# A change to a kernel

A Trainium2 kernel in raw Bass. Each change is traced through the code before it is run; then its result is given, and at the end why.

## The inputs

From the reference program:

~~~python
D_MODEL = 1024
BATCH = 1
SEQ = 256
DEPTH = 2
GROUP_WIDTH = D_MODEL // 4
HEAD_DIM = 64
N_FOX_HEADS = GROUP_WIDTH // HEAD_DIM
N_DIL_HEADS = GROUP_WIDTH // HEAD_DIM
N_DIFF_HEADS = GROUP_WIDTH // HEAD_DIM
DIFF_HALF = HEAD_DIM // 2
S5_CH = 16
S5_GROUPS = GROUP_WIDTH // S5_CH
S5_STATE = 64
BLOCK = 128
DIL_PAIRS = ((128, 1), (512, 4), (2048, 16))
REL_BUCKETS = 32
REL_MAX_EXACT = REL_BUCKETS // 2
REL_MAX_DIST = 2048
N_KEYS = 128
N_EXPERTS = N_KEYS * N_KEYS
PEER_HEADS = 8
PEER_TOPK = 16
PEER_QDIM = 256
PEER_CHUNK = 128
RMS_EPS = 1e-6
SPLIT_SIZES = [GROUP_WIDTH, GROUP_WIDTH, GROUP_WIDTH, N_FOX_HEADS,
               GROUP_WIDTH, GROUP_WIDTH, GROUP_WIDTH,
               GROUP_WIDTH, GROUP_WIDTH, GROUP_WIDTH,
               GROUP_WIDTH]
SPLIT_POINTS = [int(v) for v in np.cumsum(SPLIT_SIZES)[:-1]]
IN_WIDTH = int(sum(SPLIT_SIZES))
kernel_name = "hybrid_fox_dilated_diff_s5_peer"
~~~

The reference program's inputs, by name, type and shape:

~~~text
x: float32 [1, 256, 1024]
w_in: float32 [2, 1024, 2564]
b_forget: float32 [2, 4]
w_out: float32 [2, 1024, 1024]
norm_mix: float32 [2, 1024]
norm_ffn: float32 [2, 1024]
fox_q_norm: float32 [2, 64]
fox_k_norm: float32 [2, 64]
dil_q_norm: float32 [2, 64]
dil_k_norm: float32 [2, 64]
diff_q_norm: float32 [2, 32]
diff_k_norm: float32 [2, 32]
diff_lambda: float32 [2, 4, 32]
diff_out_norm: float32 [2, 64]
rel_bias: float32 [32, 8]
s5_a_re: float32 [2, 16, 64]
s5_a_im: float32 [2, 16, 64]
s5_log_dt: float32 [2, 16]
s5_b_re: float32 [2, 16, 64, 16]
s5_b_im: float32 [2, 16, 64, 16]
s5_c_re: float32 [2, 16, 16, 64]
s5_c_im: float32 [2, 16, 16, 64]
s5_d: float32 [2, 16, 16]
s5_glu_w: float32 [2, 256, 256]
s5_glu_b: float32 [2, 256]
peer_wq: float32 [2, 1024, 2048]
peer_keys: float32 [2, 8, 2, 128, 128]
peer_u: float32 [2, 16384, 1024]
peer_v: float32 [2, 16384, 1024]
~~~

## The kernel

This version passes the check below. Parts that the changes do not touch are left out, as marked.

~~~python
import math
from contextlib import ExitStack
import numpy as np
import concourse.bass as bass
from concourse import mybir
ALU = mybir.AluOpType
ACT = mybir.ActivationFunctionType
AX = mybir.AxisListType.X
F32 = mybir.dt.float32
U32 = mybir.dt.uint32
P = 128
D = 1024
SEQ = 256
NB = SEQ // P
DEPTH = 2
KC = D // P
GW = D // 4
HD = 64
NH = GW // HD
DH = HD // 2
S5_G, S5_C, S5_N = 16, 16, 64
NJ = S5_G * S5_N // P
BUCKETS, MAX_EXACT, MAX_DIST = 32, 16, 2048
NK = 128
NE = NK * NK
PH, TOPK = 8, 16
HP = 2 * PH
SLOTS = PH * TOPK
EPS = 1e-6
NEG = -1.0e30
RING_G = 4
RING = 2 * RING_G
PASSES = DEPTH * NB
HALVES = SLOTS // RING_G
IN_SPLIT = [GW, GW, GW, NH, GW, GW, GW, GW, GW, GW, GW]
IN_ORDER = [0, 4, 7, 10, 3, 1, 5, 8, 2, 6, 9]
IN_W = sum(IN_SPLIT)
SU, FF = 3 * GW, 4 * GW
ZQ_W = FF + NH
KV_W = IN_W - ZQ_W
KEYS, VALS = 0, 3 * GW
BANK_CUTS = [0, 512, 1024, 1412, 1796, 2180, IN_W]
WIN_SLOTS = 6
R_FQ, R_FK, R_DQ, R_DK = 0, 64, 128, 192
R_CQ, R_CK = 256, 288
R_CO = 320
R_BF = 384
R_LAM = 388
R_LC = 516
R_SD = 520
R_GB = 776
R_W = 1032
C_ID, C_TRI, C_ONE, C_MASK = 0, 128, 256, 384
C_TAU = 512
C_HM2, C_HM4 = 640, 642
C_IOTA = 646
C_W = 662
S_AR, S_AI, S_DT = 0, 8, 16
S_BR, S_BI = 24, 24 + NJ * S5_C
S_CR = S_BI + NJ * S5_C
S_CI = S_CR + GW
S_W = S_CI + GW
TWO_PI = 2.0 * math.pi
PI_A = 6.28125
PI_B = 0.0019340515136718750
PI_C = TWO_PI - PI_A - PI_B
ROUND = 12582912.0
def bc(ap, axis, n):
    dims = [list(d) for d in ap.ap]
    dims.insert(axis, [0, n])
    return bass.AP(ap.tensor, ap.offset, dims)
def rep(ap, n):
    return bass.AP(ap.tensor, ap.offset, [list(ap.ap[0]), [0, n]])
class Order:
    def __init__(self, eng, sem):
        self.eng, self.sem, self.n = eng, sem, 0
    def __call__(self, ins):
        ins.then_inc(self.sem, 1)
        self.n += 1
        self.eng.wait_ge(self.sem, self.n)
    def free(self, ins):
        ins.then_inc(self.sem, 1)
        self.n += 1
    def join(self):
        self.eng.wait_ge(self.sem, self.n)
def plan_steps():
    project = [[f"project {k}", f"project {k + 1}"] for k in range(0, KC, 2)]
    s5 = [["s5 in", "qk sums", "bu"], ["qk scale"], ["keys 0", "s5 turn back"]]
    attention = [["logits 0", "s5 scan"], ["keys 1"], ["weights 0", "logits 1"], ["s5 turn on 0", "heads 0", "keys 2"],
                 ["weights 1", "logits 2"], ["s5 turn on 1", "heads 1"], ["weights 2", "logits 3"], ["heads 2", "s5 out"],
                 ["weights 3"], ["heads 3", "s5 gate", "mixed"]]
    search = [["out 0"], ["out 1"], ["norm 1", "rows 1"], ["query 0"], ["score 0", "query 1"], ["score 1", "query 2"],
              ["pairs 0"], ["ids 0"], ["score 2", "query 3"], ["score 3"], ["pairs 1"], ["ids 1"]]
    mix = [["norm 0", "rows 0"]] + project + s5 + attention + search
    assert len(mix) <= HALVES
    plan = []
    def do(groups, n):
        for group in groups:
            for name in group:
                word = name.rsplit(" ", 1)
                if word[-1].isdigit():
                    plan.append((word[0], n, int(word[1])))
                else:
                    plan.append((name, n, 0))
    k = 1 + len(project)
    out = mix.index(["out 0"]) + 1
    do(mix[:1] + [["phases 0", "tables 0", "phases 1"]] + mix[1:k] + [["turned 0"]] + mix[k:k + 1] + [["lines"]]
       + mix[k + 1:out] + [["tables 1"]] + mix[out:out + 2] + [["turned 1"]] + mix[out + 2:], 0)
    for n in range(PASSES):
        left = list(mix) if n + 1 < PASSES else []
        for i in range(HALVES):
            plan.append(("dots", n, i))
            if i == 0 and n:
                plan.append(("gathered", n - 1, 0))
            plan.append(("weigh", n, i))
            late = not (left and left[0][0].startswith("norm"))
            if not late:
                plan.append(("rows of v", n, i))
            do(left[:1], n + 1)
            left = left[1:]
            if late:
                plan.append(("rows of v", n, i))
    plan.append(("gathered", PASSES - 1, 0))
    return plan
def trunk(nc, x_in, w_in, w_out, row_in, gain_mix, gain_ffn, s5_in, glu_w, peer_wq, keys_t, table_u, table_v,
          rel_bias, const_in, bucket_in, out):
    ctx = ExitStack()
    with ctx:
        def sb(name, shape, dt=F32):
            return ctx.enter_context(nc.sbuf_tensor(name, shape, dt))
        def sem(name):
            return ctx.enter_context(nc.semaphore(name))
        ring_u = sb("ring_u", [P, RING, D])
        ring_v = sb("ring_v", [P, RING, D])
        W = sb("W", [P, 16384])
        x = sb("x", [P, NB, D])
        h = sb("h", [P, NB, D])
        hT = sb("hT", [P, KC, P])
        zq = sb("zq", [P, ZQ_W])
        zkv = sb("zkv", [P, NB, KV_W])
        bias = sb("bias", [P, 2 * NH, SEQ])
        cst = sb("cst", [P, C_W])
        row = sb("row", [P, R_W])
        s5t = sb("s5t", [P, 3072])
        glu = sb("glu", [P, 2, GW])
        small = sb("small", [P, 768])
        mags = sb("mags", [P, DEPTH, NJ])
        zero = sb("zero", [P, P])
        ids = sb("ids", [P, NB, SLOTS], U32)
        gates = sb("gates", [P, NB, SLOTS])
        dots = sb("dots", [P, RING])
        acts = sb("acts", [P, RING])
        weights = sb("weights", [P, RING])
        diag = sb("diag", [P, RING, P])
        junk = sb("junk", [P, D], mybir.dt.bfloat16)
        win = W[:, 0:WIN_SLOTS * IN_W].rearrange("p (k n) -> p k n", n=IN_W)
        wout_v = W[:, 8192:16384].rearrange("p (k n) -> p k n", k=KC)
        wq_v = [W[:, 8192 + 4096 * i:12288 + 4096 * i].rearrange("p (k n) -> p k n", k=KC) for i in range(2)]
        T = W[:, 0:8192]
        ident, tri = cst[:, C_ID:C_ID + P], cst[:, C_TRI:C_TRI + P]
        triones = cst[:, C_TRI:C_TRI + 2 * P]
        ones, causal = cst[:, C_ONE:C_ONE + P], cst[:, C_MASK:C_MASK + P]
        hm2, hm4 = cst[:, C_HM2:C_HM2 + 2], cst[:, C_HM4:C_HM4 + 4]
        mixed = h
        def by(ap, n):
            return ap.rearrange("p (n k) -> p n k", k=n)
        cosT, sinT = by(s5t[:, 0:1024], P), by(s5t[:, 1024:2048], P)
        bT = by(s5t[:, 2048:2560], P)
# ... lines 169 to 173 left out
        kT = T[:, 3072:3584].rearrange("p (i k) -> p i k", k=SEQ)
        ybuf, sbuf, gT = T[:, 3584:3840], T[:, 3840:4096], T[:, 1024:1280]
        s5a, s5b, s5c, s5d = [by(T[:, 4096 + 1024 * i:5120 + 1024 * i], P) for i in range(4)]
        sq = T[:, 4096:5632]
        gain_m = [zkv[:, b, 0:D] for b in range(NB)]
        gain_f = T[:, 4096:5120]
        kts, qts = by(T[:, 0:2048], NK), by(T[:, 2048:4096], P)
        hit = T[:, 6272:7296].rearrange("p (n k a) -> p n k a", k=TOPK, a=TOPK)
        sc2, cand = by(T[:, 4096:4608], NK), by(T[:, 6272:7296], 2 * P)
        v16, i16f, best = by(T[:, 4736:4992], TOPK), by(T[:, 4992:5248], TOPK), by(T[:, 5248:5376], TOPK)
        posf, idf = T[:, 5376:5504], [T[:, 5504:5632], T[:, 5632:5760]]
        i16, pos = by(T[:, 5760:6016].bitcast(U32), TOPK), by(T[:, 6016:6144].bitcast(U32), TOPK)
        posd = T[:, 6144:6272].bitcast(U32)
        ps = ctx.enter_context(nc.psum_tensor("ps", [P, 8, 512], F32))
        toep = nc.dram_tensor("toep", [2 * NH, P, 512], F32, kind="Internal").ap()
        s5_dram = nc.dram_tensor("s5_dram", [DEPTH - 1, P, 3072], F32, kind="Internal").ap()
        once_in, bias_in, toep_out = sem("once_in"), sem("bias_in"), sem("toep_out")
        s5_in_done = [sem(f"s5_in_{n}") for n in range(DEPTH)]
        toep_ready, toep_ps, toep_copied, zero_set = sem("toep_ready"), sem("toep_ps"), sem("toep_copied"), sem("zero_set")
        s5_tabled, s5_out, out_stored = sem("s5_tabled"), sem("s5_out"), sem("out_stored")
        u_in = [sem(f"u_in{i}") for i in range(RING)]
        v_in = [sem(f"v_in{i}") for i in range(RING)]
        dots_done, gelu_done, weights_done, diag_ready, v_used = (
            sem("dots_done"), sem("gelu_done"), sem("weights_done"), sem("diag_ready"), sem("v_used"))
        acc_ps, x_done = sem("acc_ps"), sem("x_done")
        dve_step, act_step = sem("dve_step"), sem("act_step")
        win_in = [sem(f"win_in{k}") for k in range(WIN_SLOTS)]
        wq_in = [sem(f"wq_in{k}") for k in range(2)]
        row_load, gain_load, s5_load, glu_load, ffn_load, wout_load, keys_load = (
            sem("row_load"), sem("gain_load"), sem("s5_load"), sem("glu_load"), sem("ffn_load"), sem("wout_load"),
            sem("keys_load"))
        sumsq, mean_inv, rstd, h_ready = sem("sumsq"), sem("mean_inv"), sem("rstd"), sem("h_ready")
        rows_ps, rows_dve, rows_act = sem("rows_ps"), sem("rows_dve"), sem("rows_act")
        chunk_used, z_ps, z_dve, z_act = sem("chunk_used"), sem("z_ps"), sem("z_dve"), sem("z_act")
        s5_exp, s5_ang, s5_sin, s5_bx, s5_bt_ps = sem("s5_exp"), sem("s5_ang"), sem("s5_sin"), sem("s5_bx"), sem("s5_bt_ps")
        lam_sum, lam_exp = sem("lam_sum"), sem("lam_exp")
        qk_inv, qk_rstd, qk_ready = sem("qk_inv"), sem("qk_rstd"), sem("qk_ready")
        f_bias, f_ln, f_ready = sem("f_bias"), sem("f_ln"), sem("f_ready")
        keys_ps, keys_ready = sem("keys_ps"), sem("keys_ready")
        logit_ps, logit_max, p_exp, p_ready = sem("logit_ps"), sem("logit_max"), sem("p_exp"), sem("p_ready")
        pT_ps, pT_ready, o_ps, o_used = sem("pT_ps"), sem("pT_ready"), sem("o_ps"), sem("o_used")
        co_inv, co_rstd = sem("co_inv"), sem("co_rstd")
        uT_ps, um_ready, bu_ps, bu_used = sem("uT_ps"), sem("um_ready"), sem("bu_ps"), sem("bu_used")
# ... lines 217 to 222 left out
        def keys_bank(g):
            return 6 if g else 2
        plan = plan_steps()
        def walk(steps):
            for name, n, i in plan:
                if name in steps:
                    steps[name](n, i)
# ... lines 230 to 232 left out
        line_sb = ring_u[:, 4:8, :].rearrange("p a (n k) -> p (a n) k", k=512)
        s5p = [ring_v[:, 0, 0:S_W], ring_v[:, 7, 0:S_W]]
        ang, turns = by(ring_v[:, 1, :], P), by(ring_v[:, 2, :], P)
        bsc = [ring_v[:, 3, :], ring_u[:, 1, :]]
        tables_at = [s5t[:, :], ring_v[:, 4:7, :].rearrange("p a n -> p (a n)")]
        block = ctx.enter_context(nc.Block())
        @block.sync
        def _(sp):
            sp.dma_start(cst[:, :], const_in).then_inc(once_in, 16)
            sp.dma_start(x[:, :, :], x_in.rearrange("(b p) d -> p b d", p=P)).then_inc(once_in, 16)
            sp.dma_start(line, bucket_in).then_inc(once_in, 16)
            sp.dma_start(tab, rel_bias).then_inc(once_in, 16)
            for i in range(DEPTH):
                sp.dma_start(s5p[i], s5_in[i]).then_inc(s5_in_done[i], 16)
            def load_chunk(n, k):
                sp.dma_start(win[:, k % WIN_SLOTS, :], w_in[n // NB, k * P:(k + 1) * P, :]).then_inc(win_in[k % WIN_SLOTS], 16)
            for n in range(PASSES):
                layer, b = n // NB, n % NB
                if n:
                    sp.wait_ge(o_ps, 4 * n)
                sp.dma_start(gain_m[b], gain_mix[layer].partition_broadcast(P)).then_inc(gain_load, 16)
                if n:
                    sp.wait_ge(ids_ready, 2 * n)
                if b == 0:
                    sp.dma_start(row[:, :], row_in[layer].partition_broadcast(P)).then_inc(row_load, 16)
                for k in range(WIN_SLOTS):
                    load_chunk(n, k)
                if b == 0:
                    if layer:
                        sp.wait_ge(s5_out, 16 * layer)
                        sp.dma_start(s5t[:, :], s5_dram[layer - 1]).then_inc(s5_load, 16)
                    sp.dma_start(glu[:, :, :], glu_w[layer].rearrange("(k p) n -> p k n", p=P)).then_inc(glu_load, 16)
                for k in range(WIN_SLOTS, KC):
                    sp.wait_ge(chunk_used, KC * n + k - WIN_SLOTS + 1)
                    load_chunk(n, k)
                sp.wait_ge(z_ps, 6 * n + 6)
                sp.dma_start(wout_v, w_out[layer].rearrange("(k p) n -> p k n", p=P)).then_inc(wout_load, 16)
                if n == 0:
                    sp.wait_ge(toep_copied, 2 * NH)
                    sp.dma_start(toep.rearrange("n p k -> p n k"), line_sb).then_inc(toep_out, 16)
                    sp.wait_ge(toep_out, 16)
                    for i in range(2 * NH):
                        skew = bass.AP(toep.tensor, i * P * 512 + P - 1, [[511, P], [1, SEQ]])
                        sp.dma_start(bias[:, i, :], skew).then_inc(bias_in, 16)
                sp.wait_ge(y_ps, n + 1)
                sp.dma_start(gain_f, gain_ffn[layer].partition_broadcast(P)).then_inc(ffn_load, 16)
                sp.wait_ge(mixed_ready, n + 1)
                sp.dma_start(kts, keys_t[layer]).then_inc(keys_load, 16)
                sp.wait_ge(wo_ps, 2 * n + 2)
                for i in range(4):
                    if n == 0 and i == 2:
                        sp.wait_ge(s5_tabled, 2)
                        sp.dma_start(s5_dram[0], tables_at[1]).then_inc(s5_out, 16)
                    if i >= 2:
                        sp.wait_ge(qT_ps, 4 * n + i - 1)
                    sp.dma_start(wq_v[i % 2], peer_wq[layer, :, i * 512:(i + 1) * 512].rearrange("(k p) n -> p k n", p=P))\
                        .then_inc(wq_in[i % 2], 16)
            for b in range(NB):
                sp.wait_ge(x_done, PASSES - NB + b + 1)
                sp.dma_start(out[b * P:(b + 1) * P, :], x[:, b, :]).then_inc(out_stored, 16)
            sp.wait_ge(out_stored, 16 * NB)
        @block.scalar
        def _(a):
            step = Order(a, act_step)
            def phases(_, n):
                a.wait_ge(s5_in_done[n], 16)
                a.activation(small[:, 16:24], s5p[n][:, S_DT:S_DT + NJ], ACT.Exp).then_inc(s5_exp, 1)
                a.wait_ge(s5_ang, 2 * n + 1)
                a.activation(mags[:, n, :], small[:, 24:32], ACT.Exp).then_inc(s5_exp, 1)
            def lines_out(n, i):
                for j in range(2 * NH):
                    a.wait_ge(toep_ps, j + 1)
                    a.activation(line_sb[:, j, :], ps[:, j % 2, :], ACT.Copy).then_inc(toep_copied, 1)
            def tables(_, n):
                sinT, cosT = by(tables_at[n][:, 1024:2048], P), by(tables_at[n][:, 0:1024], P)
                a.wait_ge(s5_ang, 2 * n + 2)
                a.activation(sinT, ang, ACT.Sin).then_inc(s5_sin, 1)
                a.activation(cosT, ang, ACT.Sin, scale=0.5).then_inc(s5_sin, 1)
            def norm(n, i):
                m, b = 2 * n + i, n % NB
                if i == 0:
                    if n >= NB:
                        a.wait_ge(x_done, n - NB + 1)
                    elif n == 0:
                        a.wait_ge(once_in, 64)
                else:
                    a.wait_ge(x_ready, n + 1)
                a.wait_ge(rows_ps, m) if m else None
                a.activation(h[:, b, :], x[:, b, :], ACT.Square, accum_out=small[:, 0:1]).then_inc(sumsq, 1)
                a.wait_ge(mean_inv, m + 1)
                a.activation(small[:, 8:9], small[:, 4:5], ACT.Sqrt).then_inc(rstd, 1)
            def rows(n, i):
                m = 2 * n + i
                a.wait_ge(rows_ps, m + 1)
                a.activation(hT[:, 4:8, :], by(ps[:, 3 + 2 * i, :], P), ACT.Copy).then_inc(rows_act, 1)
                if i == 0 and n % NB == 0:
                    a.wait_ge(lam_sum, n // NB + 1)
                    a.activation(small[:, 42:44], small[:, 40:42], ACT.Exp).then_inc(lam_exp, 1)
            def project(n, k):
                if k < KC - 1:
                    return
                b = n % NB
                for bank, dst in ((1, zq[:, 512:1024]), (3, zkv[:, b, 384:768]), (5, zkv[:, b, 1152:1536])):
                    a.wait_ge(z_ps, 6 * n + bank + 1)
                    c0, c1 = BANK_CUTS[bank:bank + 2]
                    a.activation(dst, ps[:, 2 + bank, 0:c1 - c0], ACT.Copy).then_inc(z_act, 1)
            def qk_sums(n, i):
                a.wait_ge(f_bias, n + 1)
                step(a.activation(small[:, 56:60], small[:, 48:52], ACT.Abs))
                step(a.activation(small[:, 56:60], small[:, 56:60], ACT.Exp, scale=-1.0))
                a.activation(small[:, 64:68], small[:, 56:60], ACT.Ln, bias=1.0).then_inc(f_ln, 1)
                a.wait_ge(qk_inv, n + 1)
                a.activation(small[:, 128:160], small[:, 96:128], ACT.Sqrt).then_inc(qk_rstd, 1)
            def logits(n, g):
                nk = P * (n % NB + 1)
                lg = ps[:, 2:4, :].rearrange("p c n -> p (c n)")
                a.wait_ge(logit_max, 4 * n + g + 1)
                for i in range(4):
                    a.activation(pbuf[:, i, 0:nk], lg[:, i * nk:(i + 1) * nk], ACT.Exp, bias=small[:, 72 + i:73 + i],
                                 accum_out=small[:, 80 + i:81 + i]).then_inc(p_exp, 1)
            def head_weights(n, g):
                tiles = (4 if g < 2 else 2) * (n % NB + 1)
                a.wait_ge(pT_ps, 4 * n + g + 1)
                for c in range(0, tiles, 4):
                    m = min(4, tiles - c)
                    ins = a.activation(pT[:, c:c + m, :], by(ps[:, 4 + c // 4, 0:m * P], P), ACT.Copy)
                    if c + m == tiles:
                        ins.then_inc(pT_ready, 1)
                    else:
                        step(ins)
            def heads(n, g):
                if g == 3:
                    a.wait_ge(co_inv, n + 1)
                    a.activation(small[:, 196:200], small[:, 192:196], ACT.Sqrt).then_inc(co_rstd, 1)
            def s5_output(n, i):
                a.wait_ge(y_ready, n + 1)
                a.activation(ybuf, ybuf, ACT.Gelu_apprx_tanh).then_inc(g_ready, 1)
            def mix_end(n, i):
                a.wait_ge(glu_sum, n + 1)
                a.activation(sbuf, sbuf, ACT.Sigmoid).then_inc(glu_sig, 1)
            def out_rows(n, i):
                if i == 0:
                    a.wait_ge(mT_ps, n + 1)
                    a.activation(hT[:, 4:8, :], by(ps[:, 5, :], P), ACT.Copy).then_inc(mT_act, 1)
            def query(n, i):
                a.wait_ge(qT_ps, 4 * n + i + 1)
                a.activation(qts[:, 4 * i:4 * i + 4, :], by(ps[:, 6 + i % 2, :], P), ACT.Copy).then_inc(qT_ready, 1)
            def find_ids(n, q):
                half = gates[:, n % NB, q * SLOTS // 2:(q + 1) * SLOTS // 2]
                a.wait_ge(best_sub, 2 * n + q + 1)
                a.activation(half, half, ACT.Exp).then_inc(gate_exp, 1)
            def take_dots(n, i):
                m, g = HALVES * n + i, i % 2
                a.wait_ge(dots_done, RING_G * (m + 1))
                if m >= 2:
                    a.wait_ge(weights_done, m - 1)
                a.activation(acts[:, g * RING_G:(g + 1) * RING_G], dots[:, g * RING_G:(g + 1) * RING_G],
                             ACT.Gelu_apprx_tanh).then_inc(gelu_done, 1)
            def weigh(n, i):
                m, g = HALVES * n + i, i % 2
                a.wait_ge(weights_done, m + 1)
                if m >= 2:
                    a.wait_ge(v_used, RING_G * (m - 1))
                for s in range(g * RING_G, (g + 1) * RING_G):
                    a.activation(diag[:, s, :], ident, ACT.Copy, scale=weights[:, s:s + 1]).then_inc(diag_ready, 1)
            walk({"phases": phases, "lines": lines_out, "tables": tables, "norm": norm, "rows": rows, "project": project,
                  "qk sums": qk_sums, "logits": logits,
                  "weights": head_weights, "heads": heads, "s5 out": s5_output, "mixed": mix_end, "out": out_rows,
                  "query": query, "ids": find_ids, "dots": take_dots, "weigh": weigh})
        @block.vector
        def _(v):
            step = Order(v, dve_step)
            v.memset(zero[:, :], 0.0).then_inc(zero_set, 1)
            v.wait_ge(once_in, 64)
            v.tensor_copy(tabx, bc(tab, 2, P)).then_inc(toep_ready, 1)
            def reduce_angle(t, k):
                step(v.tensor_scalar(k, t, 1.0 / TWO_PI, ROUND, ALU.mult, ALU.add))
                step(v.tensor_scalar(k, k, ROUND, None, ALU.subtract))
                for part in (PI_A, PI_B, PI_C):
                    step(v.scalar_tensor_tensor(out=t, in0=k, scalar=-part, in1=t, op0=ALU.mult, op1=ALU.add))
            def phases(_, n):
                ar, ai = s5p[n][:, S_AR:S_AR + NJ], s5p[n][:, S_AI:S_AI + NJ]
                th, kk = small[:, 208:216], small[:, 216:224]
                v.wait_ge(s5_in_done[n], 16)
                v.wait_ge(s5_exp, 2 * n + 1)
                v.tensor_tensor(small[:, 24:32], small[:, 16:24], ar, ALU.mult).then_inc(s5_ang, 1)
                step(v.tensor_tensor(th, small[:, 16:24], ai, ALU.mult))
                reduce_angle(th, kk)
                step(v.tensor_tensor(ang, bc(th, 2, P), bc(cst[:, C_TAU:C_TAU + P], 1, NJ), ALU.mult))
                reduce_angle(ang, turns)
                v.tensor_scalar(ang, ang, 3.1415925, -3.1415925, ALU.min, ALU.max).then_inc(s5_ang, 1)
            def tables(_, n):
# ... lines 425 to 428 left out
                step(v.tensor_tensor(cosT, cosT, cosT, ALU.mult))
                step(v.tensor_scalar(cosT, cosT, -2.0, 1.0, ALU.mult, ALU.add))
                v.wait_ge(s5_exp, 2 * n + 2)
                nr, ni, den, t0, t1, cr, ci = [small[:, 288 + 8 * i:296 + 8 * i] for i in range(7)]
# ... lines 433 to 436 left out
                step(v.tensor_tensor(t1, ai, ai, ALU.mult))
                step(v.tensor_tensor(den, t0, t1, ALU.add))
                step(v.reciprocal(den, den))
                step(v.tensor_tensor(t0, nr, ar, ALU.mult))
                step(v.tensor_tensor(t1, ni, ai, ALU.mult))
                step(v.tensor_tensor(cr, t0, t1, ALU.add))
                step(v.tensor_tensor(cr, cr, den, ALU.mult))
                step(v.tensor_tensor(t0, ni, ar, ALU.mult))
# ... lines 445 to 456 left out
                step(v.tensor_tensor(b1, br, bc(ci, 2, S5_C), ALU.mult))
                step(v.tensor_tensor(b2, b0, b1, ALU.add))
                step(v.tensor_scalar(bx[:, 1, :, 0, :], b2, hm2[:, 0:1], None, ALU.mult))
                v.tensor_scalar(bx[:, 1, :, 1, :], b2, hm2[:, 1:2], None, ALU.mult).then_inc(s5_bx, 1)
                step(v.tensor_copy(cR, s5p[n][:, S_CR:S_CR + GW]))
                step(v.tensor_scalar(cI, s5p[n][:, S_CI:S_CI + GW], -1.0, None, ALU.mult))
            def turned(_, n):
                v.wait_ge(s5_bt_ps, n + 1)
                v.tensor_copy(tables_at[n][:, 2048:2560], ps[:, 1 - n, :]).then_inc(s5_tabled, 1)
            def norm(n, i):
                m, b = 2 * n + i, n % NB
                v.wait_ge(sumsq, m + 1)
                step(v.tensor_scalar(small[:, 4:5], small[:, 0:1], 1.0 / D, EPS, ALU.mult, ALU.add))
                v.reciprocal(small[:, 4:5], small[:, 4:5]).then_inc(mean_inv, 1)
                v.wait_ge(rstd, m + 1)
                v.wait_ge((gain_load, ffn_load)[i], 16 * (n + 1))
                v.scalar_tensor_tensor(out=h[:, b, :], in0=x[:, b, :], scalar=small[:, 8:9], in1=(gain_m[b], gain_f)[i],
                                       op0=ALU.mult, op1=ALU.mult).then_inc(h_ready, 1)
                v.wait_ge(h_ready, m + 1)
# ... lines 476 to 506 left out
            def qk_sums(n, i):
                b = n % NB
                f = small[:, 48:52]
                v.tensor_tensor(f, zq[:, FF:FF + NH], row[:, R_BF:R_BF + NH], ALU.add).then_inc(f_bias, 1)
                step(v.tensor_tensor(sq[:, 0:768], zq[:, 0:768], zq[:, 0:768], ALU.mult))
                step(v.tensor_tensor(sq[:, 768:1536], zkv[:, b, KEYS:KEYS + 768], zkv[:, b, KEYS:KEYS + 768], ALU.mult))
# ... lines 513 to 542 left out
            def s5_inputs(n, i):
                v.wait_ge(uT_ps, n + 1)
                v.tensor_tensor(T[:, 0:1024].rearrange("p (h j t) -> p h j t", h=2, j=4), bc(by(ps[:, 2, 0:256], P), 2, 4),
                                bc(bc(hm4, 1, 2), 3, P), ALU.mult).then_inc(um_ready, 1)
# ... lines 547 to 559 left out
            def s5_turn_back(n, i):
                v.wait_ge(bu_ps, n + 1)
                re, im = (ps[:, 4 + r:7 + r:2, :].rearrange("p h (j t) -> p h j t", t=P) for r in range(2))
                hv = lambda t: t.rearrange("p (h j) t -> p h j t", h=2)
                step(v.tensor_tensor(hv(s5a), hv(cosT), re, ALU.mult))
                step(v.tensor_tensor(hv(s5c), hv(sinT), im, ALU.mult))
                step(v.tensor_tensor(hv(s5b), hv(cosT), im, ALU.mult))
                v.tensor_tensor(hv(s5d), hv(sinT), re, ALU.mult).then_inc(bu_used, 1)
                v.wait_ge(bu_used, n + 1)
                step(v.tensor_tensor(s5a, s5a, s5c, ALU.add))
                step(v.tensor_tensor(s5b, s5b, s5d, ALU.subtract))
            carry = small[:, 384:400]
            def s5_scan(n, i):
                for j in range(NJ):
                    for c, buf in enumerate((s5a, s5b)):
                        init = 0.0 if n % NB == 0 else carry[:, c * NJ + j:c * NJ + j + 1]
                        step.free(v.tensor_tensor_scan(buf[:, j, :], rep(mags[:, n // NB, j:j + 1], P), buf[:, j, :], init,
                                                       ALU.mult, ALU.add))
                step.join()
            def s5_turn_on(n, i):
# ... lines 580 to 585 left out
                step(v.tensor_tensor(s5a, sinT, s5a, ALU.mult))
                v.tensor_tensor(s5b, s5a, s5b, ALU.add).then_inc(s5_state, 1)
                if n % NB == 0:
                    v.wait_ge(s5_state, n + 1)
                    step(v.tensor_copy(carry[:, 0:NJ], s5c[:, :, P - 1]))
                    step(v.tensor_copy(carry[:, NJ:2 * NJ], s5b[:, :, P - 1]))
            def logits(n, g):
                nk = P * (n % NB + 1)
                v.wait_ge(logit_ps, 4 * n + g + 1)
                lg = by(ps[:, 2:4, :].rearrange("p c n -> p (c n)")[:, 0:4 * nk], nk)
                step(v.reduce_max(small[:, 76:80], lg, AX))
                v.tensor_scalar(small[:, 72:76], small[:, 76:80], -1.0, None, ALU.mult).then_inc(logit_max, 1)
# ... lines 598 to 636 left out
            def s5_output(n, i):
                step(v.tensor_tensor(T[:, 2048:2304], zq[:, SU:SU + GW], row[:, R_SD:R_SD + GW], ALU.mult))
                v.wait_ge(y_ps, n + 1)
                v.tensor_tensor(ybuf, T[:, 2048:2304], ps[:, 6, 0:256], ALU.add).then_inc(y_ready, 1)
                v.wait_ge(y_ready, n + 1)
            def s5_gate(n, i):
                v.wait_ge(gT_ps, n + 1)
                v.tensor_copy(gT, ps[:, 6, 0:256]).then_inc(gT_ready, 1)
            def mix_end(n, i):
                v.wait_ge(glu_ps, n + 1)
                v.tensor_tensor(sbuf, ps[:, 6, 0:256], row[:, R_GB:R_GB + GW], ALU.add).then_inc(glu_sum, 1)
                v.wait_ge(glu_sig, n + 1)
                v.tensor_tensor(mixed[:, n % NB, 3 * GW:4 * GW], ybuf, sbuf, ALU.mult).then_inc(mixed_ready, 1)
            def out_rows(n, i):
                if i == 0:
                    v.wait_ge(mT_ps, n + 1)
                    v.tensor_copy(hT[:, 0:4, :], by(ps[:, 4, :], P)).then_inc(mT_dve, 1)
                else:
                    b = n % NB
                    v.wait_ge(wo_ps, 2 * n + 2)
                    v.tensor_tensor(x[:, b, :], x[:, b, :], ps[:, 2:4, :].rearrange("p c n -> p (c n)"), ALU.add).then_inc(x_ready, 1)
            def score(n, q):
                v.wait_ge(sc_ps, 4 * n + q + 1)
# ... lines 660 to 676 left out
            def pairs(n, q):
                four = [(4 * q + i, cand[:, i, :]) for i in range(4)]
                for k, c in four:
                    step.free(v.tensor_tensor(by(c, TOPK), bc(v16[:, 2 * k, :], 2, TOPK), bc(v16[:, 2 * k + 1, :], 1, TOPK), ALU.add))
                step.join()
                for k, c in four:
# ... lines 683 to 696 left out
            def find_ids(n, q):
                b, heads, half = n % NB, slice(4 * q, 4 * q + 4), slice(q * SLOTS // 2, (q + 1) * SLOTS // 2)
                g3 = by(gates[:, b, half], TOPK)
                v.tensor_tensor(g3, best[:, heads, :], bc(best[:, heads, 0], 2, TOPK), ALU.subtract).then_inc(best_sub, 1)
# ... lines 701 to 703 left out
                for s in range(2):
                    if s == 0:
                        step(v.tensor_single_scalar(posd[:, half], pos_f, 4, op=ALU.logical_shift_right))
                    else:
                        step(v.tensor_single_scalar(posd[:, half], pos_f, TOPK - 1, op=ALU.bitwise_and))
                    step(v.tensor_copy(posf[:, half], posd[:, half]))
                    step(v.tensor_tensor(hit.rearrange("p n k a -> p (n k) a"), bc(posf[:, half], 2, TOPK),
                                         bc(cst[:, C_IOTA:C_IOTA + TOPK], 1, SLOTS // 2), ALU.is_equal))
                    step(v.tensor_tensor(hit, hit, bc(i4[:, :, s, :], 2, TOPK), ALU.mult))
                    step(v.reduce_sum(idf[s][:, half], hit.rearrange("p n k a -> p (n k) a"), AX))
                step(v.scalar_tensor_tensor(out=idf[0][:, half], in0=idf[0][:, half], scalar=float(NK), in1=idf[1][:, half],
                                            op0=ALU.mult, op1=ALU.add))
                step(v.tensor_scalar(idf[0][:, half], idf[0][:, half], row[:, R_LC + 2:R_LC + 3], None, ALU.add))
                v.tensor_copy(ids[:, b, half], idf[0][:, half]).then_inc(ids_ready, 1)
                v.wait_ge(gate_exp, 2 * n + q + 1)
                step(v.reduce_sum(small[:, 400:404], g3, AX))
                step(v.reciprocal(small[:, 400:404], small[:, 400:404]))
                v.tensor_tensor(g3, g3, bc(small[:, 400:404], 2, TOPK), ALU.mult).then_inc(gates_ready, 1)
                v.wait_ge(gates_ready, 2 * n + q + 1)
            def take_dots(n, i):
                m, g, b = HALVES * n + i, i % 2, n % NB
                for j in range(RING_G):
                    s = g * RING_G + j
                    v.wait_ge(u_in[s], 16 * (m // 2 + 1))
                    if m or j:
                        v.wait_ge(dots_done, RING_G * m + j)
                    if m >= 2 and j == 0:
                        v.wait_ge(gelu_done, m - 1)
                    v.tensor_tensor_reduce(junk[:, :], ring_u[:, s, :], h[:, b, :], 1.0, 0.0, ALU.mult, ALU.add,
                                           dots[:, s:s + 1]).then_inc(dots_done, 1)
            def weigh(n, i):
                m, g, b = HALVES * n + i, i % 2, n % NB
                ss = slice(g * RING_G, (g + 1) * RING_G)
                v.wait_ge(gelu_done, m + 1)
                if m >= 2:
                    v.wait_ge(diag_ready, RING_G * (m - 1))
                v.tensor_tensor(weights[:, ss], acts[:, ss], gates[:, b, i * RING_G:(i + 1) * RING_G], ALU.mult)\
                    .then_inc(weights_done, 1)
            def gathered(n, i):
                v.wait_ge(acc_ps, n + 1)
                v.tensor_copy(x[:, n % NB, :], ps[:, 0:2, :].rearrange("p c n -> p (c n)")).then_inc(x_done, 1)
            walk({"phases": phases, "tables": tables, "turned": turned, "norm": norm, "rows": rows, "project": project, "qk sums": qk_sums, "qk scale": qk_scale, "s5 in": s5_inputs, "keys": keys,
                  "s5 turn back": s5_turn_back, "s5 scan": s5_scan, "s5 turn on": s5_turn_on, "logits": logits,
                  "weights": head_weights, "heads": heads, "s5 out": s5_output, "s5 gate": s5_gate, "mixed": mix_end,
                  "out": out_rows, "score": score, "pairs": pairs, "ids": find_ids, "dots": take_dots,
                  "weigh": weigh, "gathered": gathered})
        @block.tensor
        def _(pe):
            def turn_rows(src, bank, done):
                for k in range(KC):
                    mm = pe.transpose(ps[:, bank + k // 4, (k % 4) * P:(k % 4 + 1) * P], src[:, k * P:(k + 1) * P], ident)
                mm.then_inc(done, 1)
            pe.wait_ge(once_in, 64)
            def rows(n, i):
                m, b = 2 * n + i, n % NB
                pe.wait_ge(h_ready, m + 1)
                if i == 0 and n:
                    pe.wait_ge(sc_used, 4 * n)
                if i == 1:
                    pe.wait_ge(mT_act, n + 1)
                turn_rows(h[:, b, :], 2 + 2 * i, rows_ps)
            def turned(_, n):
                pe.wait_ge(s5_bx, n + 1)
                if n:
                    pe.wait_ge(toep_copied, 2 * NH)
                for k in range(4):
                    mm = pe.transpose(ps[:, 1 - n, k * P:(k + 1) * P], bsc[n][:, 512 + k * P:512 + (k + 1) * P], ident)
                mm.then_inc(s5_bt_ps, 1)
            def lines_out(n, i):
                pe.wait_ge(toep_ready, 1)
                pe.wait_ge(s5_tabled, 1)
                for j in range(2 * NH):
                    if j >= 2:
                        pe.wait_ge(toep_copied, j - 1)
                    pe.matmul(ps[:, j % 2, :], tabx[:, j, :], line, start=True, stop=True).then_inc(toep_ps, 1)
            def project(n, k):
                if k == 0:
# ... lines 781 to 791 left out
                if k < KC - 1:
                    mm.then_inc(chunk_used, 1)
                else:
                    pe.sem_inc(chunk_used, 1)
            def s5_inputs(n, i):
                pe.wait_ge(z_act, 3 * n + 3)
                pe.wait_ge(z_dve, 4 * n + 4)
                for j in range(2):
                    mm = pe.transpose(ps[:, 2, j * P:(j + 1) * P], zq[:, SU + j * P:SU + (j + 1) * P], ident)
                mm.then_inc(uT_ps, 1)
            def bu(n, i):
                pe.wait_ge(um_ready, n + 1)
                if n < NB:
                    pe.wait_ge(s5_tabled, 1)
                else:
                    pe.wait_ge(s5_load, 16 * (n // NB))
                for hf in range(2):
                    for r in range(2):
                        for j in range(4):
                            mm = pe.matmul(ps[:, 4 + 2 * hf + r, j * P:(j + 1) * P], bT[:, 2 * r + hf, :], um[:, 4 * hf + j, :],
                                           start=True, stop=True)
                mm.then_inc(bu_ps, 1)
# ... lines 814 to 874 left out
            def heads(n, g):
                b = n % NB
                pe.wait_ge(pT_ready, 4 * n + g + 1)
                pe.wait_ge(keys_ready, 3 * n + min(g + 2, 3))
                if g:
                    pe.wait_ge(o_used, 4 * n + g)
                v0 = VALS + (0, GW, 2 * GW, 2 * GW + P)[g]
                for i in range(4 if g < 2 else 2):
                    for s in range(b + 1):
                        mm = pe.matmul(ps[:, 7, 256 + i * HD:256 + (i + 1) * HD], pT[:, i * (b + 1) + s, :],
                                       zkv[:, s, v0 + i * HD:v0 + (i + 1) * HD], start=(s == 0), stop=(s == b))
                mm.then_inc(o_ps, 1)
            def s5_output(n, i):
                pe.wait_ge(s5_state, n + 1)
                for j in range(NJ):
                    y = ps[:, 6, j * 32:(j + 1) * 32]
                    pe.matmul(y, s5c[:, j, :], cR[:, 32 * j:32 * (j + 1)], start=True, stop=False)
                    mm = pe.matmul(y, s5b[:, j, :], cI[:, 32 * j:32 * (j + 1)], start=False, stop=True)
                mm.then_inc(y_ps, 1)
            def s5_gate(n, i):
                pe.wait_ge(g_ready, n + 1)
                for j in range(2):
                    mm = pe.transpose(ps[:, 6, j * P:(j + 1) * P], ybuf[:, j * P:(j + 1) * P], ident)
                mm.then_inc(gT_ps, 1)
            def mix_end(n, i):
                pe.wait_ge(gT_ready, n + 1)
                pe.wait_ge(glu_load, 16 * (n // NB + 1))
                for j in range(2):
                    mm = pe.matmul(ps[:, 6, 0:256], gT[:, j * P:(j + 1) * P], glu[:, j, :], start=(j == 0), stop=(j == 1))
                mm.then_inc(glu_ps, 1)
            def out_rows(n, c):
                if c == 0:
                    pe.wait_ge(mixed_ready, n + 1)
                    turn_rows(mixed[:, n % NB, :], 4, mT_ps)
                    pe.wait_ge(mT_dve, n + 1)
                    pe.wait_ge(mT_act, n + 1)
                    pe.wait_ge(wout_load, 16 * (n + 1))
                for k in range(KC):
                    mm = pe.matmul(ps[:, 2 + c, :], hT[:, k, :], wout_v[:, k, c * 512:(c + 1) * 512], start=(k == 0), stop=(k == KC - 1))
                mm.then_inc(wo_ps, 1)
            def query(n, q):
                if q == 0:
                    pe.wait_ge(rows_dve, 2 * n + 2)
                    pe.wait_ge(rows_act, 2 * n + 2)
                elif q >= 2:
                    pe.wait_ge(qT_ready, 4 * n + q - 1)
                pe.wait_ge(wq_in[q % 2], 16 * (2 * n + q // 2 + 1))
                for i in range(4):
                    for k in range(KC):
                        mm = pe.matmul(ps[:, 6 + q % 2, i * P:(i + 1) * P], wq_v[q % 2][:, k, i * P:(i + 1) * P], hT[:, k, :],
                                       start=(k == 0), stop=(k == KC - 1))
                mm.then_inc(qT_ps, 1)
            def score(n, q):
                if q == 0:
                    pe.wait_ge(keys_load, 16 * (n + 1))
                    pe.wait_ge(x_ready, n + 1)
                pe.wait_ge(qT_ready, 4 * n + q + 1)
                for i in range(4):
                    mm = pe.matmul(ps[:, 2 + q, i * NK:(i + 1) * NK], qts[:, 4 * q + i, :], kts[:, 4 * q + i, :], start=True, stop=True)
                mm.then_inc(sc_ps, 1)
            def add_rows(n, i):
                m, g, b = HALVES * n + i, i % 2, n % NB
                if i == 0:
                    if n:
                        pe.wait_ge(x_done, n)
                    else:
                        pe.wait_ge(s5_tabled, DEPTH)
                        pe.wait_ge(zero_set, 1)
                    for c in range(2):
                        pe.matmul(ps[:, c, :], zero[:, :], x[:, b, c * 512:(c + 1) * 512], start=True, stop=False,
                                  skip_group_check=True)
                for j in range(RING_G):
                    s = g * RING_G + j
                    pe.wait_ge(v_in[s], 16 * (m // 2 + 1))
                    pe.wait_ge(diag_ready, RING_G * m + j + 1)
                    for c in range(2):
                        mm = pe.matmul(ps[:, c, :], diag[:, s, :], ring_v[:, s, c * 512:(c + 1) * 512], start=False, stop=False,
                                       skip_group_check=True)
                    mm.then_inc(v_used, 1)
                if i == HALVES - 1:
                    for c in range(2):
                        mm = pe.matmul(ps[:, c, :], ident, x[:, b, c * 512:(c + 1) * 512], start=False, stop=True,
                                       skip_group_check=True)
                    mm.then_inc(acc_ps, 1)
            walk({"lines": lines_out, "turned": turned, "rows": rows, "project": project, "s5 in": s5_inputs, "bu": bu, "keys": keys, "logits": logits,
                  "weights": head_weights, "heads": heads, "s5 out": s5_output, "s5 gate": s5_gate, "mixed": mix_end,
                  "out": out_rows, "query": query, "score": score, "rows of v": add_rows})
        @block.gpsimd
        def _(gp):
            gp.wait_ge(toep_out, 16)
            gp.wait_ge(s5_out, 16 * (DEPTH - 1))
            for n in range(PASSES):
                b = n % NB
                for i in range(HALVES):
                    if i % (HALVES // 2) == 0:
                        gp.wait_ge(ids_ready, 2 * n + i // (HALVES // 2) + 1)
                    m = HALVES * n + i
                    for k in range(RING_G * i, RING_G * (i + 1)):
                        if m >= 2:
                            gp.wait_ge(dots_done, SLOTS * n + k - RING + 1)
                        gp.indirect_dma_start(ring_u[:, k % RING, :], None, table_u,
                                              bass.IndirectOffsetOnAxis(ap=ids[:, b, k:k + 1], axis=0)).then_inc(u_in[k % RING], 16)
                    for k in range(RING_G * i, RING_G * (i + 1)):
                        if m >= 2:
                            gp.wait_ge(v_used, SLOTS * n + k - RING + 1)
                        gp.indirect_dma_start(ring_v[:, k % RING, :], None, table_v,
                                              bass.IndirectOffsetOnAxis(ap=ids[:, b, k:k + 1], axis=0)).then_inc(v_in[k % RING], 16)
def shape_constants():
    c = np.zeros((P, C_W), np.float32)
    p = np.arange(P)
    c[:, C_ID:C_ID + P] = np.eye(P)
    c[:, C_TRI:C_TRI + P] = p[:, None] <= p[None, :]
    c[:, C_ONE:C_ONE + P] = 1.0
    c[:, C_MASK:C_MASK + P] = np.where(p[None, :] <= p[:, None], 0.0, NEG)
    c[:, C_TAU:C_TAU + P] = p + 1
    for i in range(2):
        c[:, C_HM2 + i] = p // 64 == i
    for i in range(4):
        c[:, C_HM4 + i] = p // 32 == i
    c[:, C_IOTA:C_IOTA + TOPK] = np.arange(TOPK)
    return c
def bucket_constants():
    dist = 255 - np.arange(512)
# ... lines 998 to 1007 left out
    c[BUCKETS + 1] = np.where(dist >= 0, 0.0, NEG)
    return c
def mask_rows():
    c = np.zeros((2, 2 * NH), np.float32)
    c[0, :NH] = c[1, NH:] = 1.0
    return c
def layer_constants():
    c = np.zeros((DEPTH, 4), np.float32)
    for n in range(DEPTH):
        lam = 0.8 - 0.6 * math.exp(-0.3 * n)
        c[n] = lam, 1.0 - lam, n * NE, 0.0
    return c
def kernel(x, w_in, b_forget, w_out, norm_mix, norm_ffn, fox_q_norm, fox_k_norm, dil_q_norm, dil_k_norm,
           diff_q_norm, diff_k_norm, diff_lambda, diff_out_norm, rel_bias, s5_a_re, s5_a_im, s5_log_dt,
# ... lines 1022 to 1024 left out
    L = DEPTH
# ... lines 1026 to 1028 left out
    def by_state(t):
        t = np.asarray(t)
        t = t.reshape((L, NJ, 2, S5_N) + t.shape[3:])
        t = np.moveaxis(t, 1, 3)
        return t.reshape((L, P, -1))
    def c_blocks(t):
        t = np.asarray(t)
        o = np.zeros((L, 2, S5_N, NJ, 2, S5_C), t.dtype)
        for g in range(2):
            o[:, g, :, :, g, :] = t.reshape(L, NJ, 2, S5_C, S5_N)[:, :, g].transpose(0, 3, 1, 2)
        return o.reshape(L, P, GW)
    parts = np.split(np.asarray(w_in), np.cumsum(IN_SPLIT)[:-1], axis=2)
    w_in = np.concatenate([parts[i] for i in IN_ORDER], axis=2)
# ... lines 1042 to 1053 left out
    args = {k: nc.dram_tensor(k, v.shape, mybir.dt.from_np(v.dtype), kind="ExternalInput").ap() for k, v in arrays.items()}
    out = nc.dram_tensor("out", (SEQ, D), F32, kind="ExternalOutput").ap()
# ... lines 1056 to 1059 left out
~~~

## The check

Each version is built for the chip and then run in the instruction-level simulator with its race detector on. The run must end, and the outputs must be finite and agree with the reference within bounds. A version can fail by a data race, a semaphore race, a deadlock, NaN or inf, wrong values, a read of memory that it has not written, or a refusal by the build. The simulator fills memory that was never written with NaN and refuses most reads of bytes that still belong to an earlier tile.

## Change 1, to the kernel above

~~~diff
--- before.py
+++ after.py
@@ -83,6 +83,13 @@
         self.n += 1
     def join(self):
         self.eng.wait_ge(self.sem, self.n)
+def summed_on_vector(n, k):
+    i = k // RING_G
+    return n + 1 < PASSES and k % RING_G == RING_G - 1 and (1 <= i <= 5 or 8 <= i <= 19)
+def tensor_sums(t):
+    return sum(not summed_on_vector(k // SLOTS, k % SLOTS) for k in range(t))
+def vector_sums(t):
+    return t - tensor_sums(t)
 def plan_steps():
     project = [[f"project {k}", f"project {k + 1}"] for k in range(0, KC, 2)]
     s5 = [["s5 in", "qk sums", "bu"], ["qk scale"], ["keys 0", "s5 turn back"]]
@@ -145,7 +152,6 @@
         glu = sb("glu", [P, 2, GW])
         small = sb("small", [P, 768])
         mags = sb("mags", [P, DEPTH, NJ])
-        zero = sb("zero", [P, P])
         ids = sb("ids", [P, NB, SLOTS], U32)
         gates = sb("gates", [P, NB, SLOTS])
         dots = sb("dots", [P, RING])
@@ -189,13 +195,13 @@
         s5_dram = nc.dram_tensor("s5_dram", [DEPTH - 1, P, 3072], F32, kind="Internal").ap()
         once_in, bias_in, toep_out = sem("once_in"), sem("bias_in"), sem("toep_out")
         s5_in_done = [sem(f"s5_in_{n}") for n in range(DEPTH)]
-        toep_ready, toep_ps, toep_copied, zero_set = sem("toep_ready"), sem("toep_ps"), sem("toep_copied"), sem("zero_set")
+        toep_ready, toep_ps, toep_copied = sem("toep_ready"), sem("toep_ps"), sem("toep_copied")
         s5_tabled, s5_out, out_stored = sem("s5_tabled"), sem("s5_out"), sem("out_stored")
         u_in = [sem(f"u_in{i}") for i in range(RING)]
         v_in = [sem(f"v_in{i}") for i in range(RING)]
         dots_done, gelu_done, weights_done, diag_ready, v_used = (
             sem("dots_done"), sem("gelu_done"), sem("weights_done"), sem("diag_ready"), sem("v_used"))
-        acc_ps, x_done = sem("acc_ps"), sem("x_done")
+        v_summed, x_done = sem("v_summed"), sem("x_done")
         dve_step, act_step = sem("dve_step"), sem("act_step")
         win_in = [sem(f"win_in{k}") for k in range(WIN_SLOTS)]
         wq_in = [sem(f"wq_in{k}") for k in range(2)]
@@ -392,9 +398,11 @@
                 m, g = HALVES * n + i, i % 2
                 a.wait_ge(weights_done, m + 1)
                 if m >= 2:
-                    a.wait_ge(v_used, RING_G * (m - 1))
-                for s in range(g * RING_G, (g + 1) * RING_G):
-                    a.activation(diag[:, s, :], ident, ACT.Copy, scale=weights[:, s:s + 1]).then_inc(diag_ready, 1)
+                    a.wait_ge(v_used, tensor_sums(RING_G * (m - 1)))
+                for j in range(RING_G):
+                    s = g * RING_G + j
+                    if not summed_on_vector(n, RING_G * i + j):
+                        a.activation(diag[:, s, :], ident, ACT.Copy, scale=weights[:, s:s + 1]).then_inc(diag_ready, 1)
             walk({"phases": phases, "lines": lines_out, "tables": tables, "norm": norm, "rows": rows, "project": project,
                   "qk sums": qk_sums, "logits": logits,
                   "weights": head_weights, "heads": heads, "s5 out": s5_output, "mixed": mix_end, "out": out_rows,
@@ -402,7 +410,6 @@
         @block.vector
         def _(v):
             step = Order(v, dve_step)
-            v.memset(zero[:, :], 0.0).then_inc(zero_set, 1)
             v.wait_ge(once_in, 64)
             v.tensor_copy(tabx, bc(tab, 2, P)).then_inc(toep_ready, 1)
             def reduce_angle(t, k):
@@ -736,12 +743,21 @@
                 ss = slice(g * RING_G, (g + 1) * RING_G)
                 v.wait_ge(gelu_done, m + 1)
                 if m >= 2:
-                    v.wait_ge(diag_ready, RING_G * (m - 1))
+                    v.wait_ge(diag_ready, tensor_sums(RING_G * (m - 1)))
                 v.tensor_tensor(weights[:, ss], acts[:, ss], gates[:, b, i * RING_G:(i + 1) * RING_G], ALU.mult)\
                     .then_inc(weights_done, 1)
+                for j in range(RING_G):
+                    s, k = g * RING_G + j, RING_G * i + j
+                    if summed_on_vector(n, k):
+                        v.wait_ge(weights_done, m + 1)
+                        v.wait_ge(v_in[s], 16 * (m // 2 + 1))
+                        v.scalar_tensor_tensor(out=x[:, b, :], in0=ring_v[:, s, :], scalar=weights[:, s:s + 1], in1=x[:, b, :],
+                                               op0=ALU.mult, op1=ALU.add).then_inc(v_summed, 1)
+                        v.wait_ge(v_summed, vector_sums(SLOTS * n + k + 1))
             def gathered(n, i):
-                v.wait_ge(acc_ps, n + 1)
-                v.tensor_copy(x[:, n % NB, :], ps[:, 0:2, :].rearrange("p c n -> p (c n)")).then_inc(x_done, 1)
+                v.wait_ge(v_used, tensor_sums(SLOTS * (n + 1)))
+                b = n % NB
+                v.tensor_tensor(x[:, b, :], x[:, b, :], ps[:, 0:2, :].rearrange("p c n -> p (c n)"), ALU.add).then_inc(x_done, 1)
             walk({"phases": phases, "tables": tables, "turned": turned, "norm": norm, "rows": rows, "project": project, "qk sums": qk_sums, "qk scale": qk_scale, "s5 in": s5_inputs, "keys": keys,
                   "s5 turn back": s5_turn_back, "s5 scan": s5_scan, "s5 turn on": s5_turn_on, "logits": logits,
                   "weights": head_weights, "heads": heads, "s5 out": s5_output, "s5 gate": s5_gate, "mixed": mix_end,
@@ -933,29 +949,22 @@
                     mm = pe.matmul(ps[:, 2 + q, i * NK:(i + 1) * NK], qts[:, 4 * q + i, :], kts[:, 4 * q + i, :], start=True, stop=True)
                 mm.then_inc(sc_ps, 1)
             def add_rows(n, i):
-                m, g, b = HALVES * n + i, i % 2, n % NB
+                m, g = HALVES * n + i, i % 2
                 if i == 0:
                     if n:
                         pe.wait_ge(x_done, n)
                     else:
                         pe.wait_ge(s5_tabled, DEPTH)
-                        pe.wait_ge(zero_set, 1)
+                for j in range(RING_G):
+                    s, k = g * RING_G + j, RING_G * i + j
+                    if summed_on_vector(n, k):
+                        continue
+                    pe.wait_ge(v_in[s], 16 * (m // 2 + 1))
+                    pe.wait_ge(diag_ready, tensor_sums(SLOTS * n + k + 1))
                     for c in range(2):
-                        pe.matmul(ps[:, c, :], zero[:, :], x[:, b, c * 512:(c + 1) * 512], start=True, stop=False,
-                                  skip_group_check=True)
-                for j in range(RING_G):
-                    s = g * RING_G + j
-                    pe.wait_ge(v_in[s], 16 * (m // 2 + 1))
-                    pe.wait_ge(diag_ready, RING_G * m + j + 1)
-                    for c in range(2):
-                        mm = pe.matmul(ps[:, c, :], diag[:, s, :], ring_v[:, s, c * 512:(c + 1) * 512], start=False, stop=False,
-                                       skip_group_check=True)
+                        mm = pe.matmul(ps[:, c, :], diag[:, s, :], ring_v[:, s, c * 512:(c + 1) * 512], start=(k == 0),
+                                       stop=(k == SLOTS - 1), skip_group_check=True)
                     mm.then_inc(v_used, 1)
-                if i == HALVES - 1:
-                    for c in range(2):
-                        mm = pe.matmul(ps[:, c, :], ident, x[:, b, c * 512:(c + 1) * 512], start=False, stop=True,
-                                       skip_group_check=True)
-                    mm.then_inc(acc_ps, 1)
             walk({"lines": lines_out, "turned": turned, "rows": rows, "project": project, "s5 in": s5_inputs, "bu": bu, "keys": keys, "logits": logits,
                   "weights": head_weights, "heads": heads, "s5 out": s5_output, "s5 gate": s5_gate, "mixed": mix_end,
                   "out": out_rows, "query": query, "score": score, "rows of v": add_rows})
@@ -976,7 +985,11 @@
                                               bass.IndirectOffsetOnAxis(ap=ids[:, b, k:k + 1], axis=0)).then_inc(u_in[k % RING], 16)
                     for k in range(RING_G * i, RING_G * (i + 1)):
                         if m >= 2:
-                            gp.wait_ge(v_used, SLOTS * n + k - RING + 1)
+                            old = SLOTS * n + k - RING
+                            if summed_on_vector(old // SLOTS, old % SLOTS):
+                                gp.wait_ge(v_summed, vector_sums(old + 1))
+                            else:
+                                gp.wait_ge(v_used, tensor_sums(old + 1))
                         gp.indirect_dma_start(ring_v[:, k % RING, :], None, table_v,
                                               bass.IndirectOffsetOnAxis(ap=ids[:, b, k:k + 1], axis=0)).then_inc(v_in[k % RING], 16)
 def shape_constants():
~~~

### Trace

1. Diff in order.
 - New helpers `summed_on_vector`, `tensor_sums` and `vector_sums` split slot numbers between two engines.
 - SBUF `zero` and the semaphores `zero_set` and `acc_ps` go; `v_summed` comes.
 - Scalar `weigh`: the `v_used` wait is recounted, and `diag` is skipped for vector slots.
 - Vector: the memset of `zero` goes. `weigh` gets a recounted `diag_ready` wait and a `scalar_tensor_tensor` from `ring_v` into `x[:, b, :]`. `gathered` waits on `v_used` and adds PSUM banks 0 and 1 to `x`.
 - Tensor `add_rows`: the zero matmul and the identity matmul go, vector slots are skipped, and the start/stop flags move to k == 0 and k == 127.
 - Gpsimd: the `ring_v` reuse wait picks `v_summed` or `v_used`.

2. Helper values. RING_G=4, SLOTS=128, HALVES=32, PASSES=4. Vector slots are k=7,11,15,19,23 and k=35,39,...,79, which is 5+12=17 per pass for n=0,1,2 and none for n=3. So `tensor_sums(128)`=111 and `tensor_sums(512)`=333+128=461. k=0 and k=127 are never vector slots, so both flag-carrying matmuls are always issued. The helpers count over global indices k//128 and k%128, and every caller passes a global count: `RING_G*(m-1)`, `SLOTS*n+k+1`, `SLOTS*(n+1)` and `old+1`.

3. PSUM accumulation without the zero matmul. Does anything stale enter banks 0 and 1? At k=0 both c values issue with `start=True` over all 512 columns of all 128 partitions. The Trainium skill's PSUM page says such a matmul clears the bits of its bank and overwrites. Later matmuls carry start=False and add. No other printed matmul targets banks 0 or 1 after `lines` and `turned`. Each pass has its own k=0, so the sum is fresh.

4. The old seed of x came through `ident` at the last half. Now `gathered` computes x + PSUM, and the vector slots have already been added into x. The total is x + 17 vector terms + 111 tensor terms, which is the same mathematical sum with no term counted twice.

5. First tensor write into banks 0 and 1. For n=0, `s5_tabled` ≥ 2 covers the vector reads in both `turned` steps; the second `turned` on the tensor engine came after `toep_copied` 8, covering the scalar reads. For n≥1, `x_done` ≥ n comes from `gathered(n-1)`, the reader of both banks. The removed `zero_set` wait guarded only `zero`, whose printed uses are gone.

6. `gathered` read. Does `v_used` cover the final matmuls? For n=0 it waits for 111, reached by k=127's increment, attached to the c=1 matmul. Matmuls complete in program order, so c=0 has finished too. The next tensor write to these banks waits for `x_done`, so no bank is shared. The add takes one PSUM input and one SBUF input, which is legal.

7. Vector sum at n=0, i=1: m=1, g=1, j=3, s=7, k=7. It waits `weights_done` ≥ 2, its own preceding increment, which makes the scalar pointer safe. It waits `v_in[7]` ≥ 16, the first gather to slot 7. At i=2, k=11, s=3, m=2, the wait is `v_in[3]` ≥ 32: slot 3 was gathered for k=3 and k=11, so 32 fits. At i=19, k=79, s=7, it is 16*10=160, the tenth gather in that slot. Afterwards it waits `v_summed` for `vector_sums(SLOTS*n+k+1)`: 1 at k=7, 2 at k=11, 17 at k=79, 18 at pass 1 k=7. Each equals the increments so far, so successive read-modify-writes of x are ordered.

8. Other accesses to `x[:, b, :]` during pass n. Previously the tensor engine read it; those reads are removed. Could the interleaved mix work of n+1 touch it? `norm(n+1, ·)` and `out_rows(n+1,1)` use block (n+1)%2, the other one. The earlier scalar Square of `norm(n,1)` on this block is covered by the vector wait on `sumsq`, and the vector's x read there by its wait on `h_ready`. The x write in `out_rows(n,1)` reaches the vector again through `x_ready`, Square and `sumsq`. `norm(n+2,0)` waits `x_done` ≥ n+1, which is `gathered(n)`. The output DMA waits for 3 and 4, the gathers of passes 2 and 3. No unordered pair.

9. `diag` and `weights` reuse. Scalar `weigh` at m=3 waits `v_used` ≥ `tensor_sums(8)`=7: items 0..6, all tensor readers of halves 0 and 1; slot 7 of `diag` was not used there. Vector `weigh` at m=3 waits `diag_ready` ≥ 7, covering scalar readers of `weights[:, 4:8]`; the vector reader of `weights[:, 7]` has been waited by `v_summed`. Tensor at k=8 waits `diag_ready` ≥ `tensor_sums(9)`=8, and the scalar's eighth increment is exactly item 8. In pass 3, k=0, it waits 333+1=334. Counts match.

10. `ring_v` reuse. The gather for k=15 has old=7, so it waits `v_summed` ≥ 1, the k=7 read. The gather for k=16 has old=8, `v_used` ≥ 8. At n=1, k=7 old=127: `v_used` ≥ 111. Each slot has just one reader per round, and the waited increment is that reader's. The reader itself waited on the prior `v_in`, so one gather per `v_in` semaphore is in flight and partial counts cannot mix. `v_used` and `v_summed` each have a single incrementing engine.

11. Deadlock, since the vector now blocks on a gather. Vector at half m needs the v gather of m, which needs u gathers of m (reuse of `dots` m-2, done) and consumers of half m-2. Tensor rows of m-2 stand in the plan before step m-1, and need scalar `diag` of m-2 plus mix step m-2 when late. The vector has already finished steps up to m-1. All engines walk one plan, and the new edge points two halves back. At the boundary, m=33: tensor rows of half 31 need nothing newer, and `x_done` for (1,0) was given before `weigh(1,0)`. At i=16 gpsimd waits `ids_ready` 2n+2, earned before pass n starts. SP load waits name earlier work. No cycle.

12. Operands of the new vector instruction: `ring_v[:, s, :]` and `x[:, b, :]` are both [128,1024] float32 SBUF, starting at partition 0, as is the pointer scalar. The Trainium skill's VectorE hang needs inputs starting in different quadrants, which is absent. In-place output equals in1 elementwise, as in `reduce_angle`.

13. Removed names: `zero`, `acc_ps`, `zero_set` have no printed use left. The left-out lines cannot be examined for them, and nothing is rested on them. `h` reuse: `norm(n+2,0)` overwrites `h[:, b, :]` after `x_done` n+1, and the last dots of pass n precede the final weights and `v_used`, so the removed `acc_ps` took no needed ordering away.

14. Weighing. No fault was found. The riskiest access is the vector's read of `ring_v` against the next gather into that slot; `gp.wait_ge(v_summed, vector_sums(old + 1))` closes it. Second is the x update, closed by the immediate `v_summed` wait. The forecast is a pass.

Verdict before the run: it passes the check (chance of passing: 93 in 100).

### Result

The version passed the check. It also gave the right result on a Trainium2 chip.

## Why change 1 passed

A near version failed with a data race:

~~~text
PsumBankConflict: PSUM bank conflict (core 0): DVE READ(ps) and the earlier PE WRITE(ps) both use PSUM bank 0, partitions 0-31, and nothing orders them: the earlier instruction is PE instruction #967 and engine DVE is only synchronized with PE instructions through #952.
Prior Instruction I-7259 :  PE Matmult wait:S[diag_ready]>=111 out=[dt.float32@ps_set:[[4096, 128], [1, 512]]] in=[dt.float32@ring_v_set+7168:[[8192, 128], [1, 512]], dt.float32@diag_set+896:[[1024, 128], [1, 128]]] start_tensor_calc=False stop_tensor_calc=True tile_size=(128, 128) tile_position=(0, 0) 
[cut]
~~~

From that version to this one:

~~~diff
--- before.py
+++ after.py
@@ -202,5 +202,5 @@
         dots_done, gelu_done, weights_done, diag_ready, v_used = (
             sem("dots_done"), sem("gelu_done"), sem("weights_done"), sem("diag_ready"), sem("v_used"))
-        v_summed, acc_ps, x_done = sem("v_summed"), sem("acc_ps"), sem("x_done")
+        v_summed, x_done = sem("v_summed"), sem("x_done")
         dve_step, act_step = sem("dve_step"), sem("act_step")
         win_in = [sem(f"win_in{k}") for k in range(WIN_SLOTS)]
@@ -756,5 +756,5 @@
                         v.wait_ge(v_summed, vector_sums(SLOTS * n + k + 1))
             def gathered(n, i):
-                v.wait_ge(acc_ps, n + 1)
+                v.wait_ge(v_used, tensor_sums(SLOTS * (n + 1)))
                 b = n % NB
                 v.tensor_tensor(x[:, b, :], x[:, b, :], ps[:, 0:2, :].rearrange("p c n -> p (c n)"), ALU.add).then_inc(x_done, 1)
@@ -966,6 +966,4 @@
                                        stop=(k == SLOTS - 1), skip_group_check=True)
                     mm.then_inc(v_used, 1)
-                if i == HALVES - 1:
-                    pe.sem_inc(acc_ps, 1)
             walk({"lines": lines_out, "turned": turned, "rows": rows, "project": project, "s5 in": s5_inputs, "bu": bu, "keys": keys, "logits": logits,
                   "weights": head_weights, "heads": heads, "s5 out": s5_output, "s5 gate": s5_gate, "mixed": mix_end,
~~~

The easiest place to break is the hand-over of PSUM banks 0 and 1 from the tensor engine to the vector engine. `gathered` reads both banks after `v.wait_ge(v_used, tensor_sums(SLOTS * (n + 1)))`. In pass 0 that is 111 = 128 - 17. Increment 111 is `mm.then_inc(v_used, 1)` on the c=1 matmul of k=127. The PSUM skill page says matmuls complete in program order and that an increment on the matmul itself fires at completion, so both banks are finished.

The near version waited on `acc_ps`, raised by a separate `pe.sem_inc(acc_ps, 1)`. The skill page says that a sequencer increment waits only for dispatch. The message agrees: the vector read of bank 0 is ordered only through PE instruction #952, while the write is #967. That matmul waits `diag_ready` >= 111, has stop True, and reads `ring_v` at +7168 and `diag` at +896, both slot 7: k=127 of pass 0, and bank 0 makes it c=0.

The other new accesses hold too. `gp.wait_ge(v_summed, vector_sums(old + 1))` holds back each gather over a row that the vector engine reads, and the `v_summed` wait after each sum orders the updates of `x`. `start=(k == 0)` opens each pass's sum afresh.

The trace in hindsight. The forecast was right. Step 6 decided it: it places the last `v_used` increment on the c=1 matmul and uses in-order completion to cover c=0, which is what the near version lost. No conclusion is false, but two sentences are too wide. Step 4's 17 vector and 111 tensor terms hold for passes 0 to 2 only; pass 3 has 128 tensor terms. Step 11's "All engines walk one plan" holds for scalar, vector and tensor only; sync and gpsimd run loops of their own, whose waits the step treats separately. The recount gives 17 vector slots and 111 tensor slots in each of passes 0 to 2, 128 tensor slots in pass 3, 461 tensor slots in all, and waits of 7, 8, 111, 160 and 334 as written. Step 13 names the removed `acc_ps` but does not say which increment replaces its ordering; step 6 does. Steps 3, 5 and 13 speak of printed lines only, and step 11's plan argument passes over left-out bodies. The simulator result settles those doubts for the checker, and the separate chip run gave the right result.

To carry over. When a change replaces the semaphore that hands a PSUM accumulation to another engine, check that the increment sits on the last matmul itself, a later matmul or a drain, rather than on a trailing `pe.sem_inc` with no covering wait or drain before it, and that the waited count equals the increments actually issued up to there after skips.
